# A change to a kernel

A Trainium2 kernel in Tile. Each change is traced through the code before it is run; then its result is given, and at the end why.

## The inputs

From the reference program:

~~~python
D_MODEL = 1024
BATCH = 1
SEQ = 1024
DEPTH = 1
D_MIX = D_MODEL
GDN_HEADS = 4
GDN_HEAD_DIM = 128
GDN_WIDTH = GDN_HEADS * GDN_HEAD_DIM
POOL_WINDOWS = (2, 4, 8, 16)
POOL_GROUPS = len(POOL_WINDOWS)
POOL_WIDTH = D_MIX - GDN_WIDTH
POOL_GROUP_DIM = POOL_WIDTH // POOL_GROUPS
CONV_K = 4
CHUNK = 64
D_FF = ((8 * D_MODEL // 3 + 255) // 256) * 256
D_IN = 4 * GDN_WIDTH + 2 * GDN_HEADS + POOL_WIDTH
N_MOD = 9
EPS = 1e-6
kernel_name = "hybrid_gdn_pool_macaron_adaln"
_drawn_inputs = setup_inputs
def setup_inputs(seed: int = 0) -> dict:
    key = jax.random.key(seed)
    ks = jax.random.split(key, 24)
    f32 = jnp.float32
    L, D = DEPTH, D_MODEL
    def nrm(k, shape, scale):
        return jax.random.normal(k, shape, f32) * scale
    def gain(k, shape):
        return 1.0 + 0.02 * jax.random.normal(k, shape, f32)
    dt = jnp.exp(jax.random.uniform(ks[11], (L, GDN_HEADS), f32, np.log(1e-3), np.log(1e-1)))
    return {
        "x": nrm(ks[0], (BATCH, SEQ, D), 1.0),
        "c": nrm(ks[1], (BATCH, D), 1.0),
        "w_ada": nrm(ks[2], (L, D, N_MOD * D), 0.5 * D ** -0.5),
        "b_ada": nrm(ks[3], (L, N_MOD * D), 0.01),
        "norm_ffn1": gain(ks[4], (L, D)),
        "ffn1_gate": nrm(ks[5], (L, D, D_FF), D ** -0.5),
        "ffn1_up": nrm(ks[6], (L, D, D_FF), D ** -0.5),
        "ffn1_down": nrm(ks[7], (L, D_FF, D), D_FF ** -0.5),
        "norm_mix": gain(ks[8], (L, D)),
        "w_in": nrm(ks[9], (L, D, D_IN), D ** -0.5),
        "conv_w": nrm(ks[10], (L, CONV_K, 3 * GDN_WIDTH), CONV_K ** -0.5),
        "a_log": jnp.log(jax.random.uniform(ks[12], (L, GDN_HEADS), f32, 1.0, 16.0)),
        "dt_bias": dt + jnp.log(-jnp.expm1(-dt)),
        "gdn_norm": gain(ks[13], (L, GDN_HEAD_DIM)),
        "pool_w": nrm(ks[14], (L, POOL_GROUPS, POOL_GROUP_DIM, POOL_GROUP_DIM), POOL_GROUP_DIM ** -0.5),
        "pool_scale": gain(ks[15], (L, POOL_WIDTH)),
        "w_out": nrm(ks[16], (L, D_MIX, D), D_MIX ** -0.5),
        "norm_ffn2": gain(ks[17], (L, D)),
        "ffn2_gate": nrm(ks[18], (L, D, D_FF), D ** -0.5),
        "ffn2_up": nrm(ks[19], (L, D, D_FF), D ** -0.5),
        "ffn2_down": nrm(ks[20], (L, D_FF, D), D_FF ** -0.5),
        "final_norm": gain(ks[21], (D,)),
    }
def setup_inputs(seed=0):
    import zlib
    import numpy as np
    out = dict(_drawn_inputs(seed))
    spreads = {}
    factors = {'b_ada': 5.518,
     'norm_ffn1': 8.0,
     'norm_mix': 8.0,
     'a_log': 2.745,
     'gdn_norm': 38.744,
     'pool_scale': 28.714,
     'norm_ffn2': 40.699,
     'final_norm': 7.84}
    for name, (base, spread) in spreads.items():
        noise = np.random.default_rng([zlib.crc32(name.encode()), seed]).standard_normal(out[name].shape)
        drawn = base * np.exp(spread * noise) if base else spread * noise
        out[name] = __import__('jax').numpy.asarray(drawn.astype(out[name].dtype))
    for name, factor in factors.items():
        out[name] = (out[name] * factor).astype(out[name].dtype)
    return out
~~~

## The kernel

This version passes the check below.

~~~python
from contextlib import ExitStack
import concourse.bass as bass
import concourse.tile as tile
from concourse import mybir
from concourse._compat import with_exitstack
from concourse.masks import make_identity
F32 = mybir.dt.float32
F32R = mybir.dt.float32r
AF = mybir.ActivationFunctionType
ALU = mybir.AluOpType
AX = mybir.AxisListType
P = 128
D = 1024
T = 1024
HT = 512
KT = D // P
DFF = 2816
NH = 4
NBH = 4
EPS = 1e-6
GROUPS = [(0, 4), (4, 4), (8, 4), (12, 4), (16, 3), (19, 3)]
WINDOWS = (2, 4, 8, 16)
@with_exitstack
def hybrid_layer_kernel(
    ctx: ExitStack,
    tc: tile.TileContext,
    x, c, w_ada, b_ada, norm_ffn1, ffn1_gate, ffn1_up, ffn1_down, norm_mix, w_in, conv_w,
    a_log, dt_bias, gdn_norm, pool_w, pool_scale, w_out, norm_ffn2, ffn2_gate, ffn2_up,
    ffn2_down, final_norm, out,
):
    nc = tc.nc
    V, S, G, PE = nc.vector, nc.scalar, nc.gpsimd, nc.tensor
    uid = [0]
    def nm(s):
        uid[0] += 1
        return f"{s}_{uid[0]}"
    const = ctx.enter_context(tc.tile_pool(name="const", bufs=1))
    apool = ctx.enter_context(tc.tile_pool(name="apool", bufs=1))
    hpool = ctx.enter_context(tc.tile_pool(name="hpool", bufs=1))
    gpool = ctx.enter_context(tc.tile_pool(name="gpool", bufs=1))
    rawp = ctx.enter_context(tc.tile_pool(name="rawp", bufs=4))
    splitp = ctx.enter_context(tc.tile_pool(name="splitp", bufs=6))
    work = ctx.enter_context(tc.tile_pool(name="work", bufs=2))
    small = ctx.enter_context(tc.tile_pool(name="small", bufs=4))
    psum = ctx.enter_context(tc.tile_pool(name="psum", bufs=2, space=bass.MemoryType.PSUM))
    dram = ctx.enter_context(tc.tile_pool(name="dram", bufs=1, space=bass.MemoryType.DRAM))
    def bank(tag="mm"):
        bufs = {"mm": 2, "aux": 3, "rec": 1, "po": 2}[tag]
        return psum.tile([P, HT], F32, tag=tag, bufs=bufs, name=nm(tag))
    def pm():
        return work.tile([P, HT], F32, tag="pm", bufs=4, name=nm("pm"))
    def cvt(n=HT):
        return work.tile([P, n], F32, tag="cv", bufs=4, padded_shape=[P, 528], name=nm("cv"))
    def gtile(i, dt=F32):
        return gpool.tile([P, HT], dt, tag=f"G{i}", name=nm(f"G{i}"))
    def atile(i):
        return apool.tile([P, HT], F32, tag=f"A{i}", name=nm(f"A{i}"))
    def htile(k, h):
        return hpool.tile([P, 2, HT], F32R, tag=f"H{k}_{h}", name=nm(f"H{k}_{h}"))
    def cst(shape, name):
        return const.tile(shape, F32, tag=name, name=name)
    ident = cst([P, P], "ident")
    make_identity(nc, ident)
    ones = cst([P, P], "ones")
    G.memset(ones, 1.0)
    mgt = cst([P, P], "mgt")
    G.affine_select(out=mgt, in_=ones, pattern=[[-1, P]], compare_op=ALU.is_gt, fill=0.0, base=0, channel_multiplier=1)
    mle = cst([P, P], "mle")
    G.affine_select(out=mle, in_=ones, pattern=[[1, P]], compare_op=ALU.is_ge, fill=0.0, base=0, channel_multiplier=-1)
    LEVELS = [16, 32, 64]
    lmask = cst([P, 3, P], "lmask")
    V.memset(lmask, 0.0)
    for i, s in enumerate(LEVELS):
        nb = P // (2 * s)
        v = lmask[:, i].rearrange("p (b two s) -> p b two s", two=2, s=s)[:, :, 0, :]
        o = ones.rearrange("p (b two s) -> p b two s", two=2, s=s)[:, :, 0, :]
        G.affine_select(out=v, in_=o, pattern=[[-2 * s, nb], [0, s]], compare_op=ALU.is_ge, fill=0.0, base=-s, channel_multiplier=1)
        G.affine_select(out=v, in_=v, pattern=[[2 * s, nb], [0, s]], compare_op=ALU.is_ge, fill=0.0, base=2 * s - 1, channel_multiplier=-1)
    ratio = cst([P, 4, 16], "ratio")
    V.memset(ratio, 1.0)
    for g, w in enumerate(WINDOWS):
        for t in range(w - 1):
            V.memset(ratio[:, g, t : t + 1], float(w) / (t + 1))
    epsc = cst([P, 1], "epsc")
    V.memset(epsc, EPS)
    neghalf = cst([P, 8], "neghalf")
    V.memset(neghalf, -0.5)
    crow = gtile(0)[0:8, 0:P]
    nc.sync.dma_start(out=crow, in_=c.rearrange("a (k p) -> (a k) p", p=P))
    xs = {}
    xv = x.rearrange("a (n p) d -> p (a n) d", p=P)
    A = {}
    def load_x(h):
        for n in range(4):
            if h == 0:
                t = hpool.tile([P, D], F32, tag=f"H{n}_1", name=nm("x"))
                nc.sync.dma_start(out=t, in_=xv[:, n])
                xs[h, n] = (t[:, 0:HT], t[:, HT:D])
            else:
                t = (gtile(8 + 2 * n), gtile(9 + 2 * n))
                for b in range(2):
                    nc.sync.dma_start(out=t[b], in_=xv[:, 4 + n, b * HT : (b + 1) * HT])
                xs[h, n] = t
    load_x(0)
    rows = gtile(2)[:, 0:P]
    rows2 = gtile(3)[0:48, 0:P]
    for lo, hi, v in ((0, 72, b_ada), (72, 80, norm_ffn1), (80, 88, norm_mix), (88, 96, norm_ffn2), (96, 100, pool_scale)):
        nc.gpsimd.dma_start(out=rows[lo:hi], in_=v.rearrange("a (k p) -> (a k) p", p=P))
    nc.gpsimd.dma_start(out=rows[100:101], in_=gdn_norm)
    nc.gpsimd.dma_start(out=rows2, in_=conv_w.rearrange("a j (k p) -> (a j k) p", p=P))
    cols = cst([P, 101], "cols")
    ccols = cst([P, 48], "ccols")
    cs = cst([P, 8], "cs")
    ps = bank("po")
    PE.transpose(ps[:, 0:8], crow, ident[0:8, 0:8])
    S.activation(cs, ps[:, 0:8], AF.Silu)
    ps = bank("po")
    PE.transpose(ps[:, 0:101], rows[0:101, :], ident[0:101, 0:101])
    PE.transpose(ps[:, 128:176], rows2, ident[0:48, 0:48])
    V.tensor_copy(cols, ps[:, 0:101])
    V.tensor_copy(ccols, ps[:, 128:176])
    def transpose_x(h):
        ss = small.tile([P, 2, 4], F32, tag="xss", bufs=2, name=nm("xss"))
        for n in range(4):
            for b in range(2):
                junk = cvt()
                if h == 0:
                    V.tensor_tensor_reduce(out=junk, in0=xs[h, n][b], in1=xs[h, n][b], scale=1.0, scalar=0.0, op0=ALU.mult, op1=ALU.add, accum_out=ss[:, b, n : n + 1])
                else:
                    S.activation(junk, xs[h, n][b], AF.Square, accum_out=ss[:, b, n : n + 1])
        rx = small.tile([P, 4], F32, tag="rx", bufs=2, name=nm("rx"))
        V.tensor_tensor(rx, ss[:, 0], ss[:, 1], op=ALU.add)
        S.activation(rx, rx, AF.Sqrt, bias=epsc, scale=1.0 / D)
        V.reciprocal(rx, rx)
        diag = cvt()
        for n in range(4):
            V.tensor_scalar(diag[:, n * P : (n + 1) * P], ident, rx[:, n : n + 1], None, op0=ALU.mult)
        for d in range(KT):
            ps = bank("aux")
            for n in range(4):
                PE.transpose(ps[:, n * P : (n + 1) * P], xs[h, n][d // 4][:, (d % 4) * P : (d % 4 + 1) * P], ident)
            A[d, h] = atile(d + 8 * h)
            S.copy(A[d, h], ps)
        ps = bank("aux")
        PE.matmul(ps, lhsT=ones, rhs=diag, start=True, stop=True)
        R = work.tile([P, HT], F32, tag="U", bufs=4, name=nm("R"))
        S.copy(R, ps)
        return R
    mod = [cst([P, 8], f"mod{j}") for j in range(9)]
    acol = [cst([P, 8], f"acol{i}") for i in range(3)]
    wav = w_ada.rearrange("a (k p) m -> p (a k) m", p=P)
    def ada_quarter(q):
        acc = work.tile([P, 2, 256], F32, tag="U", bufs=4, name=nm("ada"))
        tiles = []
        for i in range(4):
            t = hpool.tile([P, 2, 2, 256], F32, tag=f"H{4 + i}_{q % 2}", name=nm("adah"))
            for k in range(2):
                nc.sync.dma_start(out=t[:, k], in_=w_ada.rearrange("a (k p) (j m) -> p (a k) j m", p=P, m=D)[:, 2 * i + k, 0:2, q * 256 : (q + 1) * 256])
            tiles.append(t)
        for k in range(KT):
            raw = tiles[k // 2][:, k % 2]
            if k == 0:
                V.tensor_scalar(acc, raw, cs[:, 0:1], None, op0=ALU.mult)
            else:
                V.scalar_tensor_tensor(acc, raw, cs[:, k : k + 1], acc, op0=ALU.mult, op1=ALU.add)
        ps = bank("aux")
        for j in range(2):
            for i in range(2):
                PE.transpose(ps[:, (2 * j + i) * P : (2 * j + i + 1) * P], acc[:, j, i * P : (i + 1) * P], ident)
        red = small.tile([P, 4], F32, tag="red", name=nm("red"))
        V.tensor_reduce(red, ps.rearrange("p (m k) -> p m k", k=P), axis=AX.X, op=ALU.add)
        for j in range(2):
            sl = slice(q * 2, q * 2 + 2)
            V.tensor_tensor(mod[j][:, sl], red[:, 2 * j : 2 * j + 2], cols[:, j * 8 + q * 2 : j * 8 + q * 2 + 2], op=ALU.add)
        V.scalar_tensor_tensor(acol[0][:, sl], mod[1][:, sl], 1.0, cols[:, 72 + q * 2 : 74 + q * 2], op0=ALU.add, op1=ALU.mult)
    def ada_chunk(j, ch):
        m0 = j * D + ch * 512
        acc = work.tile([P, HT], F32, tag="U", bufs=4, name=nm("ada"))
        for k in range(KT):
            raw = rawp.tile([P, HT], F32, tag="raw", name=nm("adaw"))
            nc.sync.dma_start(out=raw, in_=wav[:, k, m0 : m0 + 512])
            if k == 0:
                V.tensor_scalar(acc, raw, cs[:, 0:1], None, op0=ALU.mult)
            else:
                V.scalar_tensor_tensor(acc, raw, cs[:, k : k + 1], acc, op0=ALU.mult, op1=ALU.add)
        ps = bank("aux")
        for i in range(4):
            PE.transpose(ps[:, i * P : (i + 1) * P], acc[:, i * P : (i + 1) * P], ident)
        red = small.tile([P, 4], F32, tag="red", name=nm("red"))
        V.tensor_reduce(red, ps.rearrange("p (m k) -> p m k", k=P), axis=AX.X, op=ALU.add)
        V.tensor_tensor(mod[j][:, ch * 4 : ch * 4 + 4], red, cols[:, j * 8 + ch * 4 : j * 8 + ch * 4 + 4], op=ALU.add)
    fg = [cst([P, 8], f"fg{i}") for i in range(2)]
    def make_acol(i, ch):
        sl = slice(ch * 4, ch * 4 + 4)
        V.scalar_tensor_tensor(acol[i][:, sl], mod[3 * i + 1][:, sl], 1.0, cols[:, 72 + 8 * i + ch * 4 : 76 + 8 * i + ch * 4], op0=ALU.add, op1=ALU.mult)
    def wunit(src):
        n = src.shape[1]
        raw = rawp.tile([P, 4, P], F32, tag="raw", name=nm("raw"))
        nc.sync.dma_start(out=raw[:, :n], in_=src)
        ws = splitp.tile([P, 2, 4, P], F32R, tag="split", name=nm("split"))
        S.copy(ws[:, 0, :n], raw[:, :n])
        V.tensor_tensor(ws[:, 1, :n], raw[:, :n], ws[:, 0, :n].bitcast(F32), op=ALU.subtract)
        return ws
    def wcol(w, j, off=0):
        v = w.rearrange("a (k p) f -> p (a k) f", p=P)
        return [wunit(v[:, 4 * u : 4 * u + 4, off + j * P : off + (j + 1) * P]) for u in range(2)]
    def mm3(ps, ws, j, mv, first, last):
        PE.matmul(ps, lhsT=ws[:, 0, j], rhs=mv[0], start=first, stop=False)
        PE.matmul(ps, lhsT=ws[:, 0, j], rhs=mv[1], start=False, stop=False)
        PE.matmul(ps, lhsT=ws[:, 1, j], rhs=mv[0], start=False, stop=last)
    def hi_lo(dst, src):
        S.copy(dst[0], src)
        V.tensor_tensor(dst[1], src, dst[0].bitcast(F32), op=ALU.subtract)
    H = {}
    def norm_scale(acc):
        ps = bank("aux")
        PE.matmul(ps, lhsT=ones, rhs=acc, start=True, stop=True)
        R = work.tile([P, HT], F32, tag="U", bufs=4, name=nm("R"))
        S.activation(R, ps, AF.Sqrt, bias=epsc, scale=1.0 / D)
        V.reciprocal(R, R)
        return R
    def modulate(h, R, i, src, ks=range(KT)):
        for k in ks:
            xn = pm()
            a, b = acol[i][:, k : k + 1], mod[3 * i][:, k : k + 1]
            V.scalar_tensor_tensor(xn, src[k, h], a, R, op0=ALU.mult, op1=ALU.mult)
            ht = htile(k, h)
            H[k, h] = ht
            S.activation(ht[:, 0], xn, AF.Identity, bias=b)
            V.scalar_tensor_tensor(ht[:, 1], xn, b, ht[:, 0].bitcast(F32), op0=ALU.add, op1=ALU.subtract)
    def sq_add(acc, src, first):
        if first:
            S.activation(acc, src, AF.Square)
        else:
            sq = cvt()
            S.activation(sq, src, AF.Square)
            G.tensor_tensor(acc, acc, sq, op=ALU.add)
    def new_acc():
        return work.tile([P, HT], F32, tag="U", bufs=4, name=nm("acc"))
    def proj(ps, units, h):
        for k in range(KT):
            mm3(ps, units[k // 4], k % 4, (H[k, h][:, 0], H[k, h][:, 1]), k == 0, k == KT - 1)
    def ffn(wg, wu, wd, gate, hooks, after_half, kt_outer=False):
        wdv = wd.rearrange("a (f p) d -> p (a f) d", p=P)
        def silu(ps):
            s = cvt()
            S.activation(s, ps, AF.Silu)
            return s
        def glu(i, h, ps, s):
            g32 = pm()
            V.tensor_tensor(g32, ps, s, op=ALU.mult)
            gts[i, h] = (gtile(4 * i + 2 * h, F32R), gtile(4 * i + 2 * h + 1, F32R))
            hi_lo(gts[i, h], g32)
        for gi, (f0, nf) in enumerate(GROUPS):
            gts = {}
            i0 = 0
            if gi == 0 and kt_outer:
                for f in range(2):
                    for h in range(2):
                        glu(f, h, pss[f, 1, h], silu(pss[f, 0, h]))
                i0 = 2
            elif gi == 0:
                ug, uu, ug1 = wcol(wg, f0), wcol(wu, f0), wcol(wg, f0 + 1)
                s = {}
                for h in range(2):
                    for i, u in ((0, ug), (None, uu), (1, ug1)):
                        ps = bank()
                        proj(ps, u, h)
                        if i is None:
                            glu(0, h, ps, s[0, h])
                        else:
                            s[i, h] = silu(ps)
                uu1 = wcol(wu, f0 + 1)
                for h in range(2):
                    ps = bank()
                    proj(ps, uu1, h)
                    glu(1, h, ps, s[1, h])
                i0 = 2
            for i in range(i0, nf):
                for hk in hooks.get(f0 + i, ()):
                    hk()
                ug, uu = wcol(wg, f0 + i), wcol(wu, f0 + i)
                s = []
                for h in range(2):
                    ps = bank()
                    proj(ps, ug, h)
                    s.append(silu(ps))
                for h in range(2):
                    ps = bank()
                    proj(ps, uu, h)
                    glu(i, h, ps, s[h])
            last = gi == len(GROUPS) - 1
            def down(u, d, h):
                ps = bank()
                for i in range(nf):
                    mm3(ps, u, i, gts[i, h], i == 0, i == nf - 1)
                V.scalar_tensor_tensor(A[d, h], ps, gate[:, d : d + 1], A[d, h], op0=ALU.mult, op1=ALU.add)
            if not last:
                for d in range(KT):
                    u = wunit(wdv[:, f0 : f0 + nf, d * P : (d + 1) * P])
                    for h in range(2):
                        down(u, d, h)
            else:
                for h in range(2):
                    st = after_half[0](h)
                    for d in range(KT):
                        u = wunit(wdv[:, f0 : f0 + nf, d * P : (d + 1) * P])
                        down(u, d, h)
                        after_half[1](h, d, st)
                    after_half[2](h, st)
    def make_fg(i, j):
        V.tensor_scalar(fg[i], mod[j], 0.5, None, op0=ALU.mult)
    def w0_units(u):
        return [[wunit(w.rearrange("a (k p) f -> p (a k) f", p=P)[:, 4 * u : 4 * u + 4, f * P : (f + 1) * P]) for w in (ffn1_gate, ffn1_up)] for f in range(2)]
    def first_mm(h, ks):
        for k in ks:
            for f in range(2):
                for m in range(2):
                    mm3(pss[f, m, h], w0[f][m], k % 4, (H[k, h][:, 0], H[k, h][:, 1]), k == 0, k == KT - 1)
    pss = {(f, m, 0): bank("po" if f else "mm") for f in range(2) for m in range(2)}
    R0 = transpose_x(0)
    ada_quarter(0)
    w0 = w0_units(0)
    modulate(0, R0, 0, A, range(0, 2))
    first_mm(0, range(0, 2))
    ada_quarter(1)
    modulate(0, R0, 0, A, range(2, 4))
    load_x(1)
    first_mm(0, range(2, 4))
    R1 = transpose_x(1)
    modulate(1, R1, 0, A, range(0, 4))
    ada_quarter(2)
    ada_quarter(3)
    for f in range(2):
        for m in range(2):
            pss[f, m, 1] = bank("rec" if f + m == 2 else "aux")
    first_mm(1, range(0, 4))
    w0 = w0_units(1)
    modulate(0, R0, 0, A, range(4, 8))
    first_mm(0, range(4, 8))
    modulate(1, R1, 0, A, range(4, 8))
    first_mm(1, range(4, 8))
    hooks1 = {}
    seq = [(j, ch) for j in (2, 4, 3, 5, 7, 6, 8) for ch in range(2)]
    for i, (j, ch) in enumerate(seq):
        hooks1[2 + i] = [lambda j=j, ch=ch: ada_chunk(j, ch)]
    hooks1[3].append(lambda: make_fg(0, 2))
    hooks1[8] += [lambda: make_acol(1, 0), lambda: make_acol(1, 1)]
    hooks1[14] += [lambda: make_acol(2, 0), lambda: make_acol(2, 1)]
    hooks1[15].append(lambda: make_fg(1, 8))
    park = {}
    def mid1(h, d, acc):
        sq_add(acc, A[d, h], d == 0)
        park[d, h] = dram.tile([P, HT], F32, tag=f"park{d}_{h}", name=nm("park"))
        G.dma_start(out=park[d, h], in_=A[d, h])
    def end1(i):
        def f(h, acc):
            modulate(h, norm_scale(acc), i, A)
        return f
    ffn(
        ffn1_gate, ffn1_up, ffn1_down, fg[0],
        hooks1,
        (lambda h: new_acc(), mid1, end1(1)), kt_outer=True,
    )
    wba = cst([P, KT, 8], "wba")
    nc.sync.dma_start(out=wba, in_=w_in.rearrange("a (k p) f -> p (a k) f", p=P)[:, :, 2048:2056])
    wbs = const.tile([P, KT, 16], F32R, tag="wbs", name="wbs")
    S.copy(wbs[:, :, 0:8], wba)
    V.tensor_tensor(wbs[:, :, 8:16], wba, wbs[:, :, 0:8].bitcast(F32), op=ALU.subtract)
    dtb = cst([P, 4], "dtb")
    nc.sync.dma_start(out=dtb, in_=dt_bias.partition_broadcast(P).rearrange("p a h -> p (a h)"))
    alg = cst([P, 4], "alg")
    nc.sync.dma_start(out=alg, in_=a_log.partition_broadcast(P).rearrange("p a h -> p (a h)"))
    pw = cst([P, 4, P], "pw")
    nc.sync.dma_start(out=pw, in_=pool_w.rearrange("a g i o -> i (a g) o"))
    bas = {}
    def proj_ba(h):
        ps = bank()
        for k in range(KT):
            PE.matmul(ps[0:16], lhsT=wbs[:, k], rhs=H[k, h][:, 0], start=(k == 0), stop=False)
            PE.matmul(ps[0:16], lhsT=wbs[:, k], rhs=H[k, h][:, 1], start=False, stop=(k == KT - 1))
        bas[h] = gtile(14 + h)
        S.copy(bas[h][0:16], ps[0:16])
    beta = cst([P, NH, 8], "beta")
    gg = cst([P, NH, 8], "gg")
    ex = cst([P, 3, NH, 8], "ex")
    def gates():
        ps = bank("aux")
        for n in range(8):
            PE.transpose(ps[:, n * 16 : n * 16 + 16], bas[n // 4][0:16, (n % 4) * P : (n % 4 + 1) * P], ident[0:16, 0:16])
        gt = pm()
        off = [192]
        sb = gt[:, 0:128].rearrange("p (n j) -> p n j", j=16)
        V.tensor_copy(sb, ps[:, 0:128].rearrange("p (n j) -> p n j", j=16))
        bt = gt[:, 128:192].rearrange("p (n j) -> p n j", j=8)
        V.tensor_tensor(bt, sb[:, :, 0:8], sb[:, :, 8:16], op=ALU.add)
        bv = bt[:, :, 0:4].rearrange("p n h -> p h n")
        av = bt[:, :, 4:8].rearrange("p n h -> p h n")
        def t32():
            off[0] += 32
            return gt[:, off[0] - 32 : off[0]].rearrange("p (h n) -> p h n", n=8)
        e = t32()
        S.activation(beta, bv, AF.Sigmoid)
        xx = t32()
        V.tensor_tensor(xx, av, dtb.unsqueeze(2).broadcast_to([P, NH, 8]), op=ALU.add)
        ax = t32()
        V.scalar_tensor_tensor(ax, xx, -1.0, xx, op0=ALU.mult, op1=ALU.max)
        nea = gt[:, 400:404]
        S.activation(e, ax, AF.Exp, scale=-1.0)
        S.activation(nea, alg, AF.Exp)
        s1, s2, pl = t32(), t32(), t32()
        V.tensor_scalar(s2, e, 2.0, None, op0=ALU.add)
        V.reciprocal(s2, s2)
        V.tensor_tensor(s1, e, s2, op=ALU.mult)
        V.tensor_tensor(s2, s1, s1, op=ALU.mult)
        V.tensor_scalar(pl, s2, 2.0 / 17, None, op0=ALU.mult)
        for kk in (15, 13, 11, 9, 7, 5, 3):
            V.scalar_tensor_tensor(pl, pl, 2.0 / kk, s2, op0=ALU.add, op1=ALU.mult)
        V.scalar_tensor_tensor(pl, pl, 2.0, s1, op0=ALU.add, op1=ALU.mult)
        V.tensor_scalar(xx, xx, 0.0, None, op0=ALU.max)
        V.tensor_tensor(xx, xx, pl, op=ALU.add)
        V.tensor_scalar(nea, nea, -1.0, None, op0=ALU.mult)
        V.tensor_tensor(gg, xx, nea.unsqueeze(2).broadcast_to([P, NH, 8]), op=ALU.mult)
        ps = bank("aux")
        gv = gg.rearrange("p h n -> p (h n)")
        for i, m in enumerate((mle, mgt, ones)):
            PE.matmul(ps[:, i * 32 : i * 32 + 32], lhsT=m, rhs=gv, start=True, stop=True)
        S.activation(ex.rearrange("p i h n -> p (i h n)"), ps[:, 0:96], AF.Exp)
    qk = {}
    carry = cst([P, 12, 3], "carry")
    pcarry = cst([P, 4, 16], "pcarry")
    def conv_tile(ps, ct, h, dst):
        cv = cvt(528)
        if h == 0:
            V.memset(cv[:, 13:16], 0.0)
            S.copy(carry[:, ct], ps[:, 509:512])
        else:
            S.copy(cv[:, 13:16], carry[:, ct])
        S.copy(cv[:, 16:528], ps)
        acc = cvt()
        V.tensor_scalar(acc, cv[:, 16:528], ccols[:, 36 + ct : 37 + ct], None, op0=ALU.mult)
        for j in range(3):
            V.scalar_tensor_tensor(acc, cv[:, 13 + j : 525 + j], ccols[:, j * 12 + ct : j * 12 + ct + 1], acc, op0=ALU.mult, op1=ALU.add)
        S.activation(dst, acc, AF.Silu)
    def qkv_dst(hd, which, h):
        if which < 2:
            t = atile(4 * (hd % 3) + 2 * which + h)
        else:
            t = gtile(12 + h)
        qk[hd, which, h] = t
        return t
    def proj_qkv(hd, first=False):
        order = [0, 1, 2]
        if first:
            us = [wcol(w_in, 4 * w + hd) for w in order]
            for h in range(2):
                for w in order:
                    ps = bank()
                    proj(ps, us[w], h)
                    conv_tile(ps, 4 * w + hd, h, qkv_dst(hd, w, h))
                proj_ba(h)
        else:
            for w in order:
                u = wcol(w_in, 4 * w + hd)
                for h in range(2):
                    ps = bank()
                    proj(ps, u, h)
                    conv_tile(ps, 4 * w + hd, h, qkv_dst(hd, w, h))
    zs = {}
    def proj_z(hd):
        u = wcol(w_in, 12 + hd)
        for h in range(2):
            ps = bank()
            proj(ps, u, h)
            zs[hd, h] = work.tile([P, HT], F32, tag="zs", bufs=4, name=nm("zs"))
            S.activation(zs[hd, h], ps, AF.Silu)
    mix = {}
    b4 = [P, NBH, P]
    def v4(t):
        return t.rearrange("p (n j) -> p n j", n=NBH)
    def bc_cols(cl):
        return cl.unsqueeze(2).broadcast_to(b4)
    def bc_mask(m):
        return m.unsqueeze(1).broadcast_to(b4)
    def blk(t, n):
        return t[:, n * P : (n + 1) * P]
    def sm(shape, tag, bufs=3):
        return work.tile(shape, F32, tag=tag, bufs=bufs, name=nm(tag))
    def full(t):
        return t.rearrange("(n x) -> n x", x=16512)[:, 0:16384].rearrange("n (p c) -> p n c", c=P)
    def diag_blocks(t):
        return t.rearrange("(m y) -> m y", y=2064)[:, 0:2048].rearrange("m (r c) -> m r c", c=P)[:, :, 0:16]
    ones16 = ones[0:64, 0:16].unsqueeze(1).broadcast_to([64, 16, 16])
    XD = {}
    zt = cvt()
    V.memset(zt, 0.0)
    for par in range(2):
        for h in range(2):
            XD[par, h] = dram.tile([4 * 16512], F32, tag=f"xd{par}{h}", name=f"xd{par}{h}")
            G.dma_start(out=full(XD[par, h]), in_=v4(zt))
    def gdn_base(hd, sts):
        ub, xb, tb = (pm()[0:64, 0:256].rearrange("p (r c) -> p r c", c=16) for _ in range(3))
        for h in range(2):
            ud = dram.tile([4 * 16512], F32, tag=f"ud{h}", bufs=2, name=nm("ud"))
            nc.sync.dma_start(out=full(ud), in_=v4(sts[h]["U"]))
            dv = diag_blocks(ud)
            nc.sync.dma_start(out=ub[32 * h : 32 * h + 32], in_=dv)
        G.affine_select(out=xb, in_=ones16, pattern=[[1, 16], [-1, 16]], compare_op=ALU.is_equal, fill=0.0, base=0, channel_multiplier=0)
        for j in range(15, 0, -1):
            shp = [64, j, 16 - j]
            t = tb[:, 0:j, j:16]
            V.tensor_tensor(t, ub[:, 0:j, j : j + 1].broadcast_to(shp), xb[:, j : j + 1, j:16].broadcast_to(shp), op=ALU.mult)
            V.tensor_tensor(xb[:, 0:j, j:16], xb[:, 0:j, j:16], t, op=ALU.subtract)
        for h in range(2):
            dv = diag_blocks(XD[hd % 2, h])
            nc.sync.dma_start(out=dv, in_=xb[32 * h : 32 * h + 32])
            X = gset(hd, 2, h)
            nc.sync.dma_start(out=v4(X), in_=full(XD[hd % 2, h]))
            sts[h]["X"] = X
    def gdn_levels(hd, h, st):
        U, X = st["U"], st["X"]
        for i in range(4, 7):
            XT = pm()
            if i < 6:
                V.transpose(XT, X)
            else:
                ps = bank("aux")
                for n in range(4):
                    PE.transpose(blk(ps, n), blk(X, n), ident)
                S.copy(XT, ps)
            ps = bank("aux")
            for n in range(4):
                PE.matmul(blk(ps, n), lhsT=blk(U, n), rhs=blk(XT, n), start=True, stop=True)
            W = pm()
            V.tensor_tensor(v4(W), v4(ps), bc_mask(lmask[:, i - 4]), op=ALU.mult)
            psx = bank("aux")
            for n in range(4):
                PE.matmul(blk(psx, n), lhsT=blk(W, n), rhs=blk(X, n), start=True, stop=True)
            V.tensor_tensor(X, X, psx, op=ALU.subtract)
    def gdn_pre(hd, h):
        q, k, v = (qk[hd, w, h] for w in range(3))
        ns = slice(4 * h, 4 * h + 4)
        st = {}
        rhs = pm()
        G.tensor_tensor(v4(rhs), bc_mask(mle), bc_cols(gg[:, hd, ns]), op=ALU.mult)
        ps = bank("aux")
        PE.matmul(ps, lhsT=mgt, rhs=rhs, start=True, stop=True)
        dec = pm()
        S.activation(dec, ps, AF.Exp)
        G.affine_select(out=v4(dec), in_=v4(dec), pattern=[[0, NBH], [1, P]], compare_op=ALU.is_ge, fill=0.0, base=0, channel_multiplier=-1)
        ss = sm([P, 8], "ss", 4)
        junk = sm([P, P], "junk", 1)
        ktok = gset(hd, 0, h)
        ps = bank("aux")
        for n in range(4):
            PE.transpose(blk(ps, n), blk(k, n), ident)
        S.copy(ktok, ps)
        for n in range(4):
            S.activation(junk, blk(ktok, n), AF.Square, accum_out=ss[:, n : n + 1])
        ps = bank("aux")
        for n in range(4):
            PE.transpose(blk(ps, n), blk(q, n), ident)
        for n in range(4):
            S.activation(junk, blk(ps, n), AF.Square, accum_out=ss[:, 4 + n : 5 + n])
        V.tensor_scalar(ss, ss, EPS, None, op0=ALU.add)
        r = sm([P, 8], "r", 4)
        G.tensor_tensor(r, ss, neghalf, op=ALU.pow)
        sq = sm([P, 4], "sq", 4)
        V.tensor_tensor(sq, ss[:, 0:4], r[:, 0:4], op=ALU.mult)
        w = sm([P, 4], "w", 4)
        V.tensor_tensor(w, r[:, 0:4], r[:, 0:4], op=ALU.mult)
        V.tensor_tensor(w, w, beta[:, hd, ns], op=ALU.mult)
        nw = sm([P, 4], "nw", 4)
        V.tensor_scalar(nw, w, -1.0, None, op0=ALU.mult)
        nwe = sm([P, 4], "nwe", 4)
        V.tensor_tensor(nwe, nw, ex[:, 1, hd, ns], op=ALU.mult)
        rq2 = sm([P, 4], "rq2", 4)
        rq = sm([P, 4], "rq", 4)
        V.tensor_scalar(rq, r[:, 4:8], P ** -0.5, None, op0=ALU.mult)
        V.tensor_tensor(rq2, rq, rq, op=ALU.mult)
        vp = gset(hd, 1, h)
        ps = bank("aux")
        for n in range(4):
            PE.transpose(blk(ps, n), blk(v, n), ident)
        V.tensor_tensor(v4(vp), v4(ps), bc_cols(sq), op=ALU.mult)
        psk = bank("aux")
        for n in range(4):
            PE.matmul(blk(psk, n), lhsT=blk(k, n), rhs=blk(k, n), start=True, stop=True)
        dw = pm()
        V.tensor_tensor(v4(dw), v4(dec), bc_cols(w), op=ALU.mult)
        U = sm([P, HT], "U", 4)
        V.tensor_tensor(U, psk, dw, op=ALU.mult)
        psq = bank("aux")
        for n in range(4):
            PE.matmul(blk(psq, n), lhsT=blk(k, n), rhs=blk(q, n), start=True, stop=True)
        pt = gset(hd, 3, h)
        V.tensor_tensor(pt, psq, dec, op=ALU.mult)
        st.update(q=q, k=k, ktok=ktok, vp=vp, pt=pt, U=U, nw=nw, nwe=nwe, rq=rq, rq2=rq2)
        return st
    def gset(hd, i, h):
        j = 2 * i + h
        if hd % 2 == 0:
            return atile(12 + j) if j < 4 else gtile(j - 4)
        return gtile(4 + j)
    state = {}
    def gdn_rec(hd, h, st):
        if h == 0:
            s0 = sm([P, P], "S", 2)
            V.memset(s0, 0.0)
            state[hd] = s0
        po1, po2 = bank("po"), bank("po")
        ns = slice(4 * h, 4 * h + 4)
        for n in range(4):
            g = 4 * h + n
            s0 = state[hd]
            ps = bank("rec")
            PE.matmul(blk(ps, 0), lhsT=blk(st["k"], n), rhs=s0, start=True, stop=True)
            R = sm([P, P], "Rr", 2)
            V.scalar_tensor_tensor(R, blk(ps, 0), ex[:, 0, hd, g : g + 1], blk(st["vp"], n), op0=ALU.mult, op1=ALU.subtract)
            PE.matmul(blk(po1, n), lhsT=blk(st["q"], n), rhs=s0, start=True, stop=True)
            PE.matmul(blk(ps, 1), lhsT=blk(st["X"], n), rhs=R, start=True, stop=True)
            v3 = sm([P, P], "v3", 2)
            V.tensor_scalar(v3, blk(ps, 1), st["nwe"][:, n : n + 1], None, op0=ALU.mult)
            v2 = sm([P, P], "v2", 2)
            S.mul(v2, blk(ps, 1), st["nw"][:, n : n + 1])
            PE.matmul(blk(ps, 2), lhsT=blk(st["ktok"], n), rhs=v3, start=True, stop=True)
            s1 = sm([P, P], "S", 2)
            V.scalar_tensor_tensor(s1, s0, ex[:, 2, hd, g : g + 1], blk(ps, 2), op0=ALU.mult, op1=ALU.add)
            PE.matmul(blk(po2, n), lhsT=blk(st["pt"], n), rhs=v2, start=True, stop=True)
            state[hd] = s1
        o = st["vp"]
        V.tensor_tensor(v4(o), v4(po1), bc_cols(ex[:, 0, hd, ns]), op=ALU.mult)
        V.tensor_tensor(o, o, po2, op=ALU.add)
        oss = sm([P, 4], "oss", 2)
        junk = sm([P, P], "junk", 1)
        for n in range(4):
            S.activation(junk, blk(o, n), AF.Square, accum_out=oss[:, n : n + 1])
        sc = sm([P, 4], "sc", 2)
        V.scalar_tensor_tensor(sc, oss, 1.0 / P, st["rq2"], op0=ALU.mult, op1=ALU.mult)
        V.tensor_scalar(sc, sc, EPS, None, op0=ALU.add)
        G.tensor_tensor(sc, sc, neghalf[:, 0:4], op=ALU.pow)
        V.tensor_tensor(sc, sc, st["rq"], op=ALU.mult)
        V.tensor_tensor(v4(o), v4(o), bc_cols(sc), op=ALU.mult)
        ps = po1
        for n in range(4):
            PE.transpose(blk(ps, n), blk(o, n), ident)
        mix[hd, h] = gtile(14 + h) if hd == 0 else atile(2 + 2 * hd + h)
        V.scalar_tensor_tensor(mix[hd, h], ps, cols[:, 100:101], zs[hd, h], op0=ALU.mult, op1=ALU.mult)
    def gdn_head(hd):
        sts = [gdn_pre(hd, h) for h in range(2)]
        gdn_base(hd, sts)
        return sts
    def gdn_tail(hd, sts):
        for h in range(2):
            gdn_levels(hd, h, sts[h])
        proj_z(hd)
        for h in range(2):
            gdn_rec(hd, h, sts[h])
    def pool_groups():
        pend = []
        def finish():
            g, h, po = pend.pop()
            ps = bank()
            PE.matmul(ps, lhsT=pw[:, g], rhs=po, start=True, stop=True)
            mix[4 + g, h] = gtile(h) if g == 3 else atile(10 + 2 * g + h)
            S.mul(mix[4 + g, h], ps, cols[:, 96 + g : 97 + g])
        for g in range(4):
            w = WINDOWS[g]
            u = wcol(w_in, 16 + g, 8)
            for h in range(2):
                ps = bank()
                proj(ps, u, h)
                p = cvt(528)
                if h == 0:
                    V.memset(p[:, 0:16], 0.0)
                    S.copy(pcarry[:, g], ps[:, 496:512])
                else:
                    S.copy(p[:, 0:16], pcarry[:, g])
                S.copy(p[:, 16:528], ps)
                if pend:
                    finish()
                ab = [cvt(528), cvt(528)]
                cur, sh, lo = p, 1, 0
                for lev in range(g + 1):
                    nxt = ab[lev % 2]
                    lo += sh
                    G.tensor_tensor(nxt[:, lo:528], cur[:, lo:528], cur[:, lo - sh : 528 - sh], op=ALU.add)
                    cur = nxt
                    sh *= 2
                if h == 0:
                    V.tensor_tensor(cur[:, 16:32], cur[:, 16:32], ratio[:, g], op=ALU.mult)
                po = ab[(g + 1) % 2][:, 16:528]
                V.scalar_tensor_tensor(po, cur[:, 16:528], 1.0 / w, p[:, 16:528], op0=ALU.mult, op1=ALU.subtract)
                pend.append((g, h, po))
        finish()
    proj_qkv(0, first=True)
    gates()
    gs = {0: gdn_head(0)}
    proj_qkv(1)
    for hd in range(NH):
        if hd + 1 < NH:
            gs[hd + 1] = gdn_head(hd + 1)
        gdn_tail(hd, gs[hd])
        if hd + 2 < NH:
            proj_qkv(hd + 2)
    pool_groups()
    mixs = {}
    def mix_split(k, h):
        t = htile(k, h)
        hi_lo((t[:, 0], t[:, 1]), mix[k, h])
        mixs[k, h] = (t[:, 0], t[:, 1])
    for h in range(2):
        for k in (4, 5, 6, 7, 0, 1, 2):
            mix_split(k, h)
    acc = new_acc()
    tmp = {}
    wov = w_out.rearrange("a (k p) f -> p (a k) f", p=P)
    for d in range(KT):
        tmp[d] = gtile((2, 3, 12, 13, 0, 1, 14, 15)[d])
        G.dma_start(out=tmp[d], in_=park[d, 0])
    for d in range(KT):
        u = wcol(w_out, d)
        ps = bank()
        order = [4, 5, 6, 7, 0, 1, 2]
        for i, k in enumerate(order):
            mm3(ps, u[k // 4], k % 4, mixs[k, 0], i == 0, i == len(order) - 1)
        V.scalar_tensor_tensor(tmp[d], ps, mod[5][:, d : d + 1], tmp[d], op0=ALU.mult, op1=ALU.add)
    mix_split(3, 0)
    for d in range(KT):
        u = wunit(wov[:, 3:4, d * P : (d + 1) * P])
        ps = bank()
        mm3(ps, u, 0, mixs[3, 0], True, True)
        A[d, 0] = atile((4, 5, 6, 7, 12, 13, 14, 15)[d])
        V.scalar_tensor_tensor(A[d, 0], ps, mod[5][:, d : d + 1], tmp[d], op0=ALU.mult, op1=ALU.add)
        sq_add(acc, A[d, 0], d == 0)
    mix_split(3, 1)
    modulate(0, norm_scale(acc), 2, A)
    acc = new_acc()
    for d in range(KT):
        A[d, 1] = atile((0, 1, 2, 3, 10, 11, 8, 9)[d])
        G.dma_start(out=A[d, 1], in_=park[d, 1])
    for d in range(KT):
        u = wcol(w_out, d)
        ps = bank()
        for k in range(KT):
            mm3(ps, u[k // 4], k % 4, mixs[k, 1], k == 0, k == KT - 1)
        V.scalar_tensor_tensor(A[d, 1], ps, mod[5][:, d : d + 1], A[d, 1], op0=ALU.mult, op1=ALU.add)
        sq_add(acc, A[d, 1], d == 0)
    modulate(1, norm_scale(acc), 2, A)
    fn = []
    for b in range(2):
        fn.append(work.tile([P, HT], F32, tag="zs", bufs=4, name=nm("fn")))
        nc.sync.dma_start(out=fn[b], in_=final_norm[b * HT : (b + 1) * HT].partition_broadcast(P))
    outv = out.rearrange("a (n p) d -> p (a n) d", p=P)
    def final(h, st):
        for n in range(4):
            pss = [bank("po"), bank("po")]
            ssq = sm([P, 2], "fss", 2)
            junk = cvt()
            for b in range(2):
                for i in range(4):
                    PE.transpose(blk(pss[b], i), blk(A[4 * b + i, h], n), ident)
                S.activation(junk, pss[b], AF.Square, accum_out=ssq[:, b : b + 1])
            r = sm([P, 1], "fr", 2)
            V.tensor_tensor(r, ssq[:, 0:1], ssq[:, 1:2], op=ALU.add)
            S.activation(r, r, AF.Sqrt, bias=epsc, scale=1.0 / D)
            V.reciprocal(r, r)
            for b in range(2):
                o = pm()
                V.scalar_tensor_tensor(o, pss[b], r, fn[b], op0=ALU.mult, op1=ALU.mult)
                G.dma_start(out=outv[:, 4 * h + n, b * HT : (b + 1) * HT], in_=o)
    ffn(ffn2_gate, ffn2_up, ffn2_down, fg[1], {}, (lambda h: None, lambda h, d, st: None, final))
_INS = ['x', 'c', 'w_ada', 'b_ada', 'norm_ffn1', 'ffn1_gate', 'ffn1_up', 'ffn1_down', 'norm_mix', 'w_in', 'conv_w',
        'a_log', 'dt_bias', 'gdn_norm', 'pool_w', 'pool_scale', 'w_out', 'norm_ffn2', 'ffn2_gate', 'ffn2_up',
        'ffn2_down', 'final_norm']
def kernel(**inputs):
    import numpy as _np
    import concourse.bacc as _bacc
    from concourse.bass_utils import run_bass_kernel_spmd as _run
    nc = _bacc.Bacc("TRN2", target_bir_lowering=False, num_devices=1)
    arrays, args = {}, []
    for name in _INS:
        a = _np.ascontiguousarray(inputs[name])
        arrays[f"in_{name}"] = a
        args.append(nc.dram_tensor(f"in_{name}", a.shape, mybir.dt.from_np(a.dtype), kind="ExternalInput").ap())
    args.append(nc.dram_tensor("out_0", (1, T, D), F32, kind="ExternalOutput").ap())
    with tile.TileContext(nc) as tc:
        hybrid_layer_kernel(tc, *args)
    r = _run(nc, [arrays], core_ids=[0])
    return r.results[0]["out_0"]
~~~

## The check

Each version is built for the chip and then run in the instruction-level simulator with its race detector on. The run must end, and the outputs must be finite and agree with the reference within bounds. A version can fail by a data race, a semaphore race, a deadlock, NaN or inf, wrong values, a read of memory that it has not written, or a refusal by the build. The simulator fills memory that was never written with NaN and refuses most reads of bytes that still belong to an earlier tile. Tile gives a tile its slot at its first write; tiles of one tag take their slots in the order in which the code first writes them, while other ready work may be reordered; a deadlock over slots is found when the kernel is built.

## Change 1, to the kernel above

~~~diff
--- before.py
+++ after.py
@@ -29,7 +29,17 @@
     ffn2_down, final_norm, out,
 ):
     nc = tc.nc
-    V, S, G, PE = nc.vector, nc.scalar, nc.gpsimd, nc.tensor
+    pinned = set()
+    class Pin:
+        def __init__(self, engine, key):
+            self.engine, self.key = engine, key
+        def __getattr__(self, name):
+            f = getattr(self.engine, name)
+            def g(*args, **kwargs):
+                ins = f(*args, **kwargs)
+                return tc.keep_in_program_order(ins) if self.key in pinned else ins
+            return g
+    V, S, G, PE = Pin(nc.vector, "V"), Pin(nc.scalar, "S"), nc.gpsimd, Pin(nc.tensor, "PE")
     uid = [0]
     def nm(s):
         uid[0] += 1
@@ -153,7 +163,7 @@
         acc = work.tile([P, 2, 256], F32, tag="U", bufs=4, name=nm("ada"))
         tiles = []
         for i in range(4):
-            t = hpool.tile([P, 2, 2, 256], F32, tag=f"H{4 + i}_{q % 2}", name=nm("adah"))
+            t = hpool.tile([P, 2, 2, 256], F32, tag=f"H{4 + i}_{q // 3}", name=nm("adah"))
             for k in range(2):
                 nc.sync.dma_start(out=t[:, k], in_=w_ada.rearrange("a (k p) (j m) -> p (a k) j m", p=P, m=D)[:, 2 * i + k, 0:2, q * 256 : (q + 1) * 256])
             tiles.append(t)
@@ -317,6 +327,7 @@
             for f in range(2):
                 for m in range(2):
                     mm3(pss[f, m, h], w0[f][m], k % 4, (H[k, h][:, 0], H[k, h][:, 1]), k == 0, k == KT - 1)
+    pinned.add("V")
     pss = {(f, m, 0): bank("po" if f else "mm") for f in range(2) for m in range(2)}
     R0 = transpose_x(0)
     ada_quarter(0)
@@ -330,16 +341,18 @@
     R1 = transpose_x(1)
     modulate(1, R1, 0, A, range(0, 4))
     ada_quarter(2)
-    ada_quarter(3)
     for f in range(2):
         for m in range(2):
             pss[f, m, 1] = bank("rec" if f + m == 2 else "aux")
     first_mm(1, range(0, 4))
+    modulate(0, R0, 0, A, range(4, 6))
+    ada_quarter(3)
+    modulate(0, R0, 0, A, range(6, 8))
     w0 = w0_units(1)
-    modulate(0, R0, 0, A, range(4, 8))
     first_mm(0, range(4, 8))
     modulate(1, R1, 0, A, range(4, 8))
     first_mm(1, range(4, 8))
+    pinned.clear()
     hooks1 = {}
     seq = [(j, ch) for j in (2, 4, 3, 5, 7, 6, 8) for ch in range(2)]
     for i, (j, ch) in enumerate(seq):
~~~

### Trace

1. The hunks in order.
 - Hunk 1 wraps the vector, scalar and tensor engines in `Pin`. While its key is in `pinned`, each returned instruction goes through `tc.keep_in_program_order`.
 - Hunk 2 changes the tags of the four `adah` tiles from `H{4+i}_{q % 2}` to `H{4+i}_{q // 3}`.
 - Hunk 3 pins key "V" before `pss` is made.
 - Hunk 4 moves `ada_quarter(3)` from before the h=1 `pss` banks to after `first_mm(1, range(0, 4))`. It splits `modulate(0, R0, 0, A, range(4, 8))` into 4..5 before that quarter and 6..7 after it, both ahead of `w0_units(1)`, and clears the pin at the end. It touches, among others, PSUM tags aux, rec, mm and po, and SBUF tags H4..H7, U, pm, raw and split.

2. `Pin`. `S` and `PE` have keys "S" and "PE", which are never added, so their `g` returns `ins` unchanged. Only vector instructions between `pinned.add("V")` and `pinned.clear()` are affected. `make_identity(nc, ident)` takes `nc` itself and bypasses the wrapper. The body of `tc.keep_in_program_order` is not printed; by its name it orders vector instructions as traced. The returned value is not used by any caller in this region. Operands are passed through as before.

3. Tags of the `adah` tiles. q=0, 1, 2 give `q // 3 = 0`, so tags H4_0..H7_0; q=3 gives H4_1..H7_1. Each tag has one slot.
 - Quarter 1 waits for quarter 0's vector reads, and quarter 2 for quarter 1's. Those reads depend on nothing later.
 - `[P, 2, 2, 256]` F32 is 4096 bytes per partition, as is `[P, 2, HT]` F32R. No growth.
 - `load_x(0)` uses H0_1..H3_1, which are different tags.

4. Does the split modulate find its H slots and columns? `modulate(..., range(4, 6))` writes H4_0 and H5_0, last held by quarter 2, whose vector reads come earlier. It reads `acol[0][:, 4:6]` and `mod[0][:, 4:6]`. Quarter 2 writes `slice(4, 6)` of both, with the 4:6 norm columns from `cols[:, 76:78]`. That is in order. `range(6, 8)` writes H6_0 and H7_0 and reads columns 6 and 7, which quarter 3 writes. It now follows quarter 3 in the code, so the written columns precede the reads. `modulate(1, R1, 0, A, range(4, 8))` takes H4_1..H7_1 after quarter 3's raw tiles; those tiles are released by quarter 3's accumulation alone.

5. PSUM slots of tag aux: `bufs = {"mm": 2, "aux": 3, ...}`. The h=1 banks come from `bank("rec" if f + m == 2 else "aux")`:
 - (0,0): sum 0, aux.
 - (0,1): sum 1, aux.
 - (1,0): sum 1, aux.
 - (1,1): sum 2, rec.
 So three aux tiles, the full count of the tag.

6. When do those three take their slots? At their first write, in `first_mm(1, range(0, 4))` with k=0: `mm3(pss[f, m, 1], ..., k == 0, ...)`. The earlier aux users (`transpose_x(1)`'s eight transposes and its ones matmul, then quarter 2's transposes) are read by `S.copy` or `V.tensor_reduce` with no later dependence, so their slots free up. After k=0 all three aux slots belong to `pss[0,0,1]`, `pss[0,1,1]` and `pss[1,0,1]`.

7. When are they released? Their remaining writers are `first_mm(1, range(4, 8))`, with `last` at k=7. The only readers are in `ffn` under `kt_outer`: `silu(pss[f, 0, h])` and `glu(f, h, pss[f, 1, h], ...)`. So no slot frees before the k=7 matmuls of h=1.

8. What does quarter 3 need? It runs `ps = bank("aux")`, and its first write is `PE.transpose(ps[:, ...], acc[:, j, ...], ident)`. This is a fourth live aux tile. Tiles of one tag are first written in code order, and this one now comes after `first_mm(1, range(0, 4))`, so it cannot be served ahead of the three. It must wait for one of them to be released.

9. Could the release happen without quarter 3? The k=6 and k=7 matmuls of h=1 read `H[6, 1]` and `H[7, 1]`. `modulate` makes these with `acol[0][:, k : k + 1]` and `mod[0][:, k : k + 1]`, columns 6 and 7. Those columns come only from quarter 3: `sl = slice(6, 8)`, from `red`, which reduces that same aux bank. The chain closes: quarter 3 transpose → `red` → `acol[0][:, 6:8]` → `H[6,1]` → `first_mm(1, 6..7)` → `silu`/`glu` reading `pss` → aux slot → quarter 3 transpose. Nothing in it depends on timing.

10. Was the old order free of this? There `ada_quarter(3)` preceded the `pss[f, m, 1]` banks, so its aux tile was written, reduced and released before `first_mm(1, ...)` took the third slot. The move is what creates the cycle. The vector pin is not needed for it.

11. Remaining places.
 - Tag split has 6 slots. The first `w0` holds 4 and the second asks for 4, so two of the second must wait for `first_mm(1, range(0, 4))`, which reads the first `w0` last and comes earlier in the code. Its inputs `H[0..3, 1]` come from earlier vector work, so the pinned order does not block it.
 - Tag U has 4 slots: R0, R1 and one or two `acc`. The `acc` of quarter 3 can fill and then sits waiting for its transpose.
 - Tag raw is released by its split alone.
 - Banks mm and po hold h=0's accumulators, and no other user of them comes between.

12. Weighing. The pin, the new tags and the split modulate hold up as far as the printed lines show. The unprinted `keep_in_program_order` leaves a small chance of a builder refusal. The fault met first, and certain on every schedule, is the fourth aux tile behind three accumulators that need its result. The forecast is a slot deadlock, expected to be found while the kernel is being built.

Verdict before the run: it deadlocks (chance of passing: 2 in 100).

### Result

The version deadlocked.

~~~text
DeadlockException: Deadlock detected!
Tile adaw_177_844 (needed by I-845, InstDMACopy from kernel.py::191) is waiting for a slot of tag 'raw' of pool 'rawp' (bufs=4); all of that tag's slots are held by raw_144_675, raw_146_680, raw_148_685, raw_150_690.
Tile aux_138_655 (needed by I-656, InstMatmult from kernel.py::39) is waiting for a slot of tag 'aux' of pool 'psum' (bufs=3); all of that tag's slots are held by aux_125_572, aux_126_573, aux_127_574.
If the tiles on a line above must be live at the same time, raise bufs= for their tag or give some of them another tag.
  line 800, in kernel: with tile.TileContext(nc) as tc:
~~~

## Trying a fix

Steps 8 and 9 found it: `aux_138_655`, needed by I-656, is `ada_quarter(3)`'s bank, and `aux_125_572`, `aux_126_573`, `aux_127_574` are the three h=1 accumulators. All eight banks then hold accumulators, so another tag cannot help; the quarter must precede them. The `raw` line likely follows from that stall.

~~~diff
--- before.py
+++ after.py
@@ -342,10 +342,10 @@
     modulate(1, R1, 0, A, range(0, 4))
     ada_quarter(2)
+    modulate(0, R0, 0, A, range(4, 6))
+    ada_quarter(3)
     for f in range(2):
         for m in range(2):
             pss[f, m, 1] = bank("rec" if f + m == 2 else "aux")
     first_mm(1, range(0, 4))
-    modulate(0, R0, 0, A, range(4, 6))
-    ada_quarter(3)
     modulate(0, R0, 0, A, range(6, 8))
     w0 = w0_units(1)
~~~

Quarter 3's aux bank is now written and reduced before the third h=1 accumulator needs its slot, which breaks the cycle. The pin, the tags and the split `modulate` stay, with columns 4 and 5 used before quarter 3. Tag U needs R0, R1 and at most two `acc`, within 4; split's second four wait only for earlier work. The main risk is a fault in the pinned order that the deadlock hid, which seems small. Chance of passing: 92 in 100.

The patched version passed the check.

The run confirms that quarter 3 placed before the h=1 banks builds and passes with the pin and the new tags kept; it was not run on a chip. It cures the cycle but gives up quarter 3's place after `first_mm(1, range(0, 4))`. "the quarter must precede them" is too strong: preceding one aux accumulator's first write, or keeping fewer accumulators live, also frees a slot. The moved `modulate` was not tested alone.

## Why change 1 failed

The deciding rule is that a tag's tiles take their slots in the code order of their first writes, as the stated check says. A short-lived tile traced after enough long-lived ones to fill the tag therefore waits for one of them, even when they need its result. Before the change, quarter 3's bank was first written ahead of the h=1 accumulators' first writes and its reduction needed none of them, and that order protected these lines.

On a chip. The build stops while the instructions are being ordered, so no program exists and nothing reaches a chip.

The trace in hindsight. Steps 5 to 9 decided it and hold. Step 11 is false at "Tag raw is released by its split alone": the vector half of that split, `V.tensor_tensor(ws[:, 1, :n], raw[:, :n], ...)`, is pinned and in `w0_units(1)` is traced after quarter 3's reduction, so the release waits for that reduction too. This is very likely why all four `raw` slots were held. Step 12's trust in the pin rested on the unprinted `keep_in_program_order`; the patched version keeps the pin and passes. Step 10's claim that the pin is not needed for the `aux` cycle agrees with the code but was not run.

To carry over. When a producer that borrows a slot is moved after the first writes of long-lived tiles of the same tag, such as accumulators in PSUM, count the live tiles against `bufs`. Then check whether any of them needs that producer's result before it can be released.
